# A change to a kernel

A Trainium2 kernel in raw Bass. Each change is traced through the code before it is run; then its result is given, and at the end why.

## The inputs

From the reference program:

~~~python
D_MODEL = 1024
BATCH = 1
SEQ = 256
DEPTH = 2
GRID_W = 64
CTX_LEN = 256
HEAD_DIM = 64
BLOCK = 128
WINDOW = 128
ROPE_BASE = 10000.0
NORM_EPS = 1e-6
NEG_INF = -1e30
N_BRANCH = 4
BRANCH_WIDTH = 256
RW_HEADS = 4
RW_WIDTH = RW_HEADS * HEAD_DIM
RW_DECAY_LORA = 64
RW_AAA_LORA = 64
RW_MV_LORA = 32
RW_GATE_LORA = 128
RW_GN_EPS = 64e-5
SW_HEADS = 4
SW_KV_HEADS = 2
MLA_HEADS = 4
MLA_NOPE = 64
MLA_ROPE = 32
MLA_V = 64
MLA_Q_RANK = 256
MLA_KV_RANK = 128
GA_HEADS = 4
GA_KV_HEADS = 2
D_FF = 3584
N_EXPERTS = 8
TOP_K = 2
D_FF_EXPERT = 3584
MOE_BLOCK = 128
IN_WIDTHS = (4 * RW_WIDTH,
             SW_HEADS * HEAD_DIM, SW_KV_HEADS * HEAD_DIM, SW_KV_HEADS * HEAD_DIM,
             MLA_Q_RANK, MLA_KV_RANK, MLA_ROPE,
             GA_HEADS * HEAD_DIM, GA_KV_HEADS * HEAD_DIM, GA_KV_HEADS * HEAD_DIM,
             N_BRANCH * D_MODEL)
kernel_name = 'hybrid_flow_backbone'
~~~

The reference program's inputs, by name, type and shape:

~~~text
x: float32 [1, 256, 1024]
c: float32 [1, 1024]
ctx: float32 [1, 256, 1024]
c_ctx: float32 [1024]
w_mod: float32 [2, 1024, 6144]
b_mod: float32 [2, 6144]
norm1: float32 [2, 1024]
norm2: float32 [2, 1024]
w_in: float32 [2, 1024, 6560]
w_branch: float32 [2, 4, 256, 1024]
w_out: float32 [2, 1024, 1024]
rw_mu: float32 [2, 2, 1024]
rw_w0: float32 [2, 2, 256]
rw_w1: float32 [2, 2, 256, 64]
rw_w2: float32 [2, 2, 64, 256]
rw_a0: float32 [2, 2, 256]
rw_a1: float32 [2, 2, 256, 64]
rw_a2: float32 [2, 2, 64, 256]
rw_v0: float32 [1, 256]
rw_v1: float32 [1, 256, 32]
rw_v2: float32 [1, 32, 256]
rw_g1: float32 [2, 256, 128]
rw_g2: float32 [2, 128, 256]
rw_k_k: float32 [2, 256]
rw_k_a: float32 [2, 256]
rw_r_k: float32 [2, 256]
rw_ln_w: float32 [2, 256]
rw_ln_b: float32 [2, 256]
sw_sink: float32 [2, 4]
mla_q_norm: float32 [2, 256]
mla_w_uq: float32 [2, 256, 384]
mla_kv_norm: float32 [2, 128]
mla_w_ukv: float32 [2, 128, 512]
ga_q_norm: float32 [2, 64]
ga_k_norm: float32 [2, 64]
ffn_w1: float32 [1, 1024, 3584]
ffn_w3: float32 [1, 1024, 3584]
ffn_w2: float32 [1, 3584, 1024]
moe_router: float32 [1, 1024, 8]
moe_w1: float32 [1, 8, 1024, 3584]
moe_w3: float32 [1, 8, 1024, 3584]
moe_w2: float32 [1, 8, 3584, 1024]
final_norm: float32 [1024]
~~~

## The kernel

This version passes the check below. Parts that the changes do not touch are left out, as marked.

~~~python
import numpy as np
import concourse.bass as bass
from concourse import mybir
from contextlib import ExitStack
P = 128
D = 1024
KD = D // P
CTX = 256
LAT = 256
TOK = CTX + LAT
DEPTH = 2
UW = 2048
# ... lines 13 to 18 left out
HD = 64
# ... lines 20 to 22 left out
PAIRS = FF // UC
SLOTS = 128
MOE_UNITS = 3 * PAIRS
AHEAD = 3
# ... lines 27 to 103 left out
IN_ORDER = (6, 7, 2, 3, 4, 5, 0, 1)
# ... lines 105 to 110 left out
        rows, cols = key
# ... lines 112 to 115 left out
    def tick(self, sem, *step):
        self.count[sem.name] = self.count.get(sem.name, 0) + 1
        self.marks[step] = (sem.name, self.count[sem.name])
        return sem, 1
# ... lines 120 to 125 left out
def backbone(nc, wstream, small, vecs, consts, router, xin, out, known):
# ... lines 127 to 129 left out
    with ctx:
# ... lines 131 to 162 left out
        es = sb("es", [P, 4])
        rs = sb("rs", [P, 4])
        bank = [ctx.enter_context(nc.psum_tensor(f"bank{i}", [P, TOK], F32)) for i in range(8)]
# ... lines 166 to 174 left out
        tick = book.tick
        by_name = {s.name: s for s in (unit_used, products, vectors, scalars, pooled)}
        def done(*step):
            name, value = book.known.get(step, ("products", 1))
            return by_name[name], value
        def T(i, n=1):
            return arena[:, i, :] if n == 1 else arena[:, i:i + n, :]
        def V(name, i=0, n=1):
            return vec[:, VEC[name] + i:VEC[name] + i + n]
        def C(name, n=128, at=0):
            return cn[:, CN[name] + at:CN[name] + at + n]
        def S(name, at=0, n=128):
# ... lines 187 to 260 left out
        acc = T(4, 4).rearrange("p a b -> p (a b)").rearrange("p (k t) -> p k t", k=KD)
        def part(name, shape, at):
            return nc.alloc_sbuf_tensor_at(name, shape, F32R, offset=at)
        def tile_at(i):
            return arena_at + 4 * TOK * i
        wh = part("weights_high", [P, 4, HALF], high_at)
        ring_low = part("weights_low", [P, RING, UW], ring_at)
        more = T(25, 12).rearrange("p a b -> p (a b)").rearrange("p (s w) -> p s w", s=MOE_RING - RING)
        more_low = part("more_weights_low", [P, MOE_RING - RING, UW], tile_at(25))
        def split_tiles(name, i, n=KD):
            return part(name, [P, n, TOK], tile_at(i))
        h_low = part("h_low", [P, KD, TOK], hT_at)
        h_parts = {"rwkv": (split_tiles("h_high_rwkv", 28), split_tiles("h_low_rwkv", 36)),
                   "attention": (split_tiles("h_high_attention", 28), split_tiles("h_low_attention", 36)),
                   "gates": (split_tiles("h_high_gates", 8), h_low),
# ... lines 276 to 283 left out
        more_high = part("more_weights_high", [P, UW], tile_at(37))
        def moe_high(q):
            a = q % AHEAD
            return more_high[:, :] if a == 2 else wh[:, 2 * a:2 * a + 2, :].rearrange("p a w -> p (a w)")
        def half_at(j):
            u, b = HALVES[j]
            return u, slice(b * HALF, (b + 1) * HALF)
        xh = part("tokens_high", [P, KD, SLOTS], tile_at(8))
        xl = part("tokens_low", [P, KD, SLOTS], tile_at(10))
        gh = part("hidden_high", [P, FT, SLOTS], tile_at(14))
# ... lines 294 to 302 stand in the diff
        def per_pass(s):
            return MOE_UNITS if s is moe_used else book.known.get(("pass", s.name), 1)
        def in_pass(i, *step):
            name, value = book.known.get(step, ("e_products", 1))
            s = by_name[name]
            return s, (i + 1) * per_pass(s) + value
        block = ctx.enter_context(nc.Block())
        @block.sync
        def _(sp):
# ... lines 312 to 329 left out
            with sp.Fori(1, EXPERTS * MOE_UNITS // MOE_RING) as i:
                for s in range(MOE_RING):
                    sp.wait_ge(moe_used, MOE_RING * i + (MOE_UNITS + s - MOE_RING + 1))
# ... lines 333 to 335 left out
            def load(first, j, q):
                s = q % MOE_RING
                sp.wait_ge(moe_used, j * MOE_UNITS + ((EXPERTS + 1) * MOE_UNITS + q - MOE_RING + 1))
                sp.dma_start(moe_slot(s)[0], wstream[first + q]).then_inc(moe_loaded[s], 16)
            def first_unit(j):
                e = sp.value_load(over_i[0:1, bass.ds(j + 1, 1)], min_val=0, max_val=EXPERTS - 1)
                return sp.snap(e * MOE_UNITS + DENSE_UNITS)
# ... lines 343 to 358 left out
        def _(pe):
            def mm(o, lhsT, rhs, first=True, last=True):
                return nc.tensor.matmul(o, lhsT, rhs, start=first, stop=last)
# ... lines 362 to 376 left out
            def project(o, w, stage, l, cols, width=P):
                high, low = h_parts[stage]
# ... lines 379 to 423 left out
            def project_two(o, stage, l, *steps):
                halves = [next_half() for _ in range(2)]
                high, low = h_parts[stage]
# ... lines 427 to 433 left out
            def rwkv_in(l):
                if l:
                    project_two(bank[0:2], "rwkv", l, *(("f product", l, t) for t in IN_ORDER[0:2]))
                for i, t in enumerate(IN_ORDER):
                    if i >= 2 * l:
                        j, *w = next_half()
                        if i >= 4:
                            pe.wait_ge(*done("f0", l, IN_ORDER[i - 4]))
# ... lines 442 to 473 left out
            def second_decays(l):
                half_rows = slice(HD, 2 * HD)
                for j in range(2):
                    pe.wait_ge(*done("f0", l, IN_ORDER[4 + j]))
# ... lines 478 to 494 left out
            def kk_spread(l):
                pe.wait_ge(*done("kk scale", l))
# ... lines 497 to 510 left out
            def turn_v(l):
                pe.wait_ge(*done("v", l, 1))
                for c in range(NCH):
# ... lines 514 to 518 left out
                    if c % 2:
                        ins.then_inc(*tick(products, "v turned", l, c // 2))
# ... lines 521 to 525 left out
            def across(o, to, left, right, of):
                for h in range(4):
                    ins = mm(o[to, h * HD:(h + 1) * HD], left[of, h, :], right[of, h, :])
                return ins
# ... lines 530 to 562 left out
            def carry_across(l, m):
                first, second = ends(groups[m][0])
                pe.wait_ge(*done("W", l, m))
                for p in range(2):
# ... lines 567 to 570 left out
                    ins.then_inc(*tick(products, "u across product", l, m, p))
            def carry_state(l, m):
                d, c = groups[m]
                for p in range(2):
                    pe.wait_ge(*done("u across", l, m, p))
# ... lines 576 to 588 left out
            def carry_y(l, m):
                d, c = groups[m]
                if c * CH >= lo(l):
                    from_u, from_v = AR2_of[m % 2]
                    for p in range(2):
                        pe.wait_ge(*done("u across", l, m, p))
# ... lines 595 to 612 left out
            def gram_blocks(l, n):
# ... lines 614 to 618 left out
                gram_across(l, n)
# ... lines 620 to 629 left out
            def gram_across(l, n):
                d, c = groups[n]
                first, second = ends(d)
                for q in range(2):
                    for p in range(2):
                        ins = mm(bank[2 + p][second, (4 + q) * HD:(5 + q) * HD], ar_of[d][rows(p), q, c, 0, second],
                                 bh(d, q)[rows(p), of_chunk(c, first)])
                ins.then_inc(*tick(products, "gram across", l, n))
# ... lines 638 to 641 left out
            def across_second(l, n):
                first, second = ends(groups[n][0])
                pe.wait_ge(*done("G2", l, n))
                pe.wait_ge(*done("FC", l, n))
                across(bank[3], first, FW[:, 0], FG_of[n % 2][:, 1], second).then_inc(*tick(products, "W product", l, n))
            def solve(l, n):
                d, c = groups[n]
# ... lines 649 to 663 stand in the diff
                    across_second(l, n - 1)
# ... lines 665 to 670 stand in the diff
                pe.wait_ge(*done("F1", l, n))
                four(bank[4][:, 256:512], D2[:, 0], FG[:, 0]).then_inc(*tick(products, "F2 product", l, n))
                if n >= 2:
                    pe.wait_ge(*done("group end", l, n - 2))
                if n == 0:
                    pe.wait_ge(*done("hats", l, 0, 1))
                    for j in range(2):
                        pe.wait_ge(*done("decay", l, 1, j))
                for q in range(2):
# ... lines 680 to 685 stand in the diff
                    for p in range(2):
                        ins = mm(bank[2 + p][:, 2 * q * P:2 * q * P + 2 * P], kh(d, q)[rows(p), cols],
                                 ar_of[d][rows(p), q, c, :, :])
                ins.then_inc(*tick(products, "gram k", l, n))
                if n:
                    carry_u(l, n - 1)
                else:
# ... lines 693 to 703 left out
                for i in range(4):
                    ins = nc.tensor.transpose(bank[2][:, i * P:(i + 1) * P],
                                              (bh(d, i) if i < 2 else kh(d, i - 2))[:, cols], C("ident"))
                ins.then_inc(*tick(products, "bk turned", l, n))
# ... lines 708 to 713 left out
                across(bank[3], second, FG[:, 0], EC[:, 1], second).then_inc(*tick(products, "FC product", l, n))
# ... lines 715 to 732 left out
            def attention_in(l):
# ... lines 734 to 740 left out
                def head_sum(j):
                    pe.wait_ge(*done("group end", l, 7))
                    mm(bank[4 + j][:, own_cols], C("heads"), T(Y_ + j)[:, own_cols]).then_inc(*tick(products, "y sum", l, j))
# ... lines 744 to 795 left out
                def values(b):
# ... lines 797 to 800 left out
                    high, low = h_parts["attention"]
# ... lines 802 to 851 left out
            def attention(l):
# ... lines 853 to 880 left out
                def head(n):
                    br, q, nk, _, hs = pairs[n]
                    for s in range(2):
                        pe.wait_ge(*done("turned", l, n, s))
# ... lines 885 to 894 left out
                def turn(n):
                    for s in range(2):
                        pe.wait_ge(*done("probs", l, n, s))
                        if n:
                            pe.wait_ge(*done("turned", l, n - 1, s))
# ... lines 900 to 1026 left out
            for i in range(4):
                for k in range(4):
                    ins = nc.tensor.transpose(bank[2 + i][:, k * P:(k + 1) * P],
                                              hT[:, i % 2 * 4 + k, CTX + i // 2 * P:CTX + (i // 2 + 1) * P], C("ident"))
                ins.then_inc(*tick(products, "tokens turned", i))
            pe.wait_ge(*done("picks"))
            mm(bank[6][:, 0:8], C("tri"), picked[:, 0, :])
            mm(bank[6][:, 8:16], C("ones"), picked[:, 0, :], True, False)
            mm(bank[6][:, 8:16], C("tri"), picked[:, 1, :], False, True)
            mm(bank[6][:, 16:24], C("ones"), picked[:, 0, :], True, False)
            mm(bank[6][:, 16:24], C("ones"), picked[:, 1, :], False, True).then_inc(*tick(products, "ranks"))
            def gather_tokens(b):
                for k in range(4):
                    for t in range(2):
                        ins = mm(bank[b][:, k * P:(k + 1) * P], ftm[:, t, (4 * b + k) * P:(4 * b + k + 1) * P],
                                 pm[:, 0, t, :], t == 0, t == 1)
# ... lines 1043 to 1049 stand in the diff
                    high, low = moe_high(q), moe_slot(q)[1]
                    for o, left, cols, first, _ in factors:
                        mm(o, left[0], high[:, cols], first, False)
                        mm(o, left[1], high[:, cols], False, False)
                    pe.wait_ge(*low_done)
                    for o, left, cols, _, last in factors:
                        ins = mm(o, left[0], low[:, cols], False, last)
                    return ins.then_inc(*tick(moe_used, "spent", q))
                book.again(moe_used)
                def turn_hidden(p):
                    pe.wait_ge(*in_pass(i, "hidden", p))
                    pe.wait_ge(*(in_pass(i, "hidden low", p - 2) if p >= 2 else in_pass(i - 1, "hidden low", PAIRS - 2 + p)))
                    for c in range(2):
                        ins = nc.tensor.transpose(bank[5 - 3 * (p % 2)][:, c * P:(c + 1) * P],
                                                  ghid[:, p % 2, c * P:(c + 1) * P], C("ident"))
                    ins.then_inc(*tick(e_products, "hidden turned", p))
                def scatter_last(g):
                    if g < 2:
                        pe.wait_ge(*in_pass(i - 1, "y kept", g))
                        pe.wait_ge(*in_pass(i - 1, "gathered low", g))
                    else:
                        pe.wait_ge(*in_pass(i, "added", g - 2))
                    scatter_rows(g).then_inc(*tick(e_products, "scattered", g))
                for p in range(PAIRS):
                    for b in range(2):
                        q = 2 * p + b
                        pe.wait_ge(*(in_pass(i, "high", q) if q >= AHEAD else in_pass(i - 1, "next high", q)))
                        if q == 0:
                            pe.wait_ge(*in_pass(i - 1, "gathered low", 1))
                        if b == 0:
                            pe.wait_ge(*(in_pass(i, "hidden", p - 2) if p >= 2 else in_pass(i - 1, "hidden", PAIRS - 2 + p)))
                        by_unit(q, [(bank[3 + p % 2][:], (xh[:, 4 * b + k, :], xl[:, 4 * b + k, :]),
                                     slice(k * TOK, (k + 1) * TOK), b == 0 and k == 0, b == 1 and k == 3)
                                    for k in range(4)],
                                in_pass(i, "low", q) if q >= AHEAD else in_pass(i - 1, "next low", q))
                    if p:
                        turn_hidden(p - 1)
                    if p == 1:
                        for g in range(2):
                            scatter_last(g)
# ... lines 1090 to 1100 stand in the diff
                    pe.wait_ge(*(in_pass(i, "added", 3) if b else in_pass(i, "gates kept")))
                    gather_tokens(b).then_inc(*tick(e_products, "gathered", b))
                for q in range(PAIRS):
                    if q == 0:
                        pe.wait_ge(*in_pass(i - 1, "y kept", 0))
                        pe.wait_ge(*in_pass(i - 1, "y kept", 1))
                        pe.wait_ge(*in_pass(i, "hidden low", PAIRS - 3))
                    if q >= PAIRS - 2:
                        pe.wait_ge(*in_pass(i, "hidden low", q))
                    pe.wait_ge(*in_pass(i, "high", 2 * PAIRS + q))
                    by_unit(2 * PAIRS + q,
                            [(bank[6 + n][:], (gh[:, 2 * q + c, :], gl[:, 2 * q + c, :]),
                              slice(c * D + n * 512, c * D + n * 512 + 512), q == 0 and c == 0, q == PAIRS - 1 and c == 1)
                             for c in range(2) for n in range(2)], in_pass(i, "low", 2 * PAIRS + q))
# ... lines 1115 to 1118 left out
            pe.sem_inc(moe_used, MOE_UNITS)
            pe.wait_ge(*done("tokens kept", 3))
            pe.wait_ge(*done("first picked"))
            for b in range(2):
                gather_tokens(b).then_inc(*tick(products, "first gathered", b))
# ... lines 1124 to 1131 left out
            for g in range(4):
                if g >= 2:
                    pe.wait_ge(*done("last added", g - 2))
                else:
                    pe.wait_ge(*in_pass(again + (EXPERTS - 1), "y kept", g))
                    pe.wait_ge(*in_pass(again + (EXPERTS - 1), "gathered low", g))
# ... lines 1138 to 1142 left out
        def _(act):
            act.dma_start(cn[:, 0:FIRST_CN], consts[:, 0:FIRST_CN]).then_inc(const_loaded, 16)
            def f(o, i, func, **kw):
                return nc.scalar.activation(o, i, func, **kw)
            def own():
                act.wait_ge(scalars, book.reached(scalars))
            def root(o, i, scale, eps, *step):
                f(o, i, ACT.Sqrt, scale=scale, bias=eps).then_inc(*tick(scalars, *step))
# ... lines 1151 to 1168 left out
            def h_high(stage, l, k, cols):
                high, _ = h_parts[stage]
                f(high[:, k, cols], hT[:, k, cols], ACT.Copy).then_inc(*tick(scalars, "h high", stage, l, k))
# ... lines 1172 to 1187 left out
            def weights_high(upto):
                while split[0] < upto:
# ... lines 1190 to 1195 left out
                    f(wh[:, j % 4, :], ring[:, u % RING, cols], ACT.Copy).then_inc(*tick(scalars, "weights high", j))
            act.wait_ge(vec_loaded, 16)
            f(csil[:, :, 0:2], V("c", 0, 16).rearrange("p (s k) -> p k s", s=2), ACT.Silu).then_inc(*tick(scalars, "silu c"))
            def mod_row(l, m, half, b):
                act.wait_ge(*done("mod row product", l, m))
                f(T(ROWS)[:, half * UC:(half + 1) * UC], bank[b][:, 0:UC], ACT.Copy).then_inc(*tick(scalars, "mod row", l, m))
# ... lines 1202 to 1227 left out
            for l in range(DEPTH):
# ... lines 1229 to 1234 left out
                def inner():
                    for n, (name, func, dst) in enumerate((("w1", ACT.Tanh, TH_), ("a1", ACT.Copy, AH_),
                                                           ("g1", ACT.Sigmoid, GH_), ("v1", ACT.Copy, VH_))[:3 + l]):
# ... lines 1238 to 1240 left out
                def decays(d):
                    for j in range(2):
                        act.wait_ge(*done("decay product", l, d, j))
                        f(X(d, LW_, j), bank[j if d else 4 + j][:], ACT.Sigmoid, bias=V("w0", l * 4 + d * 2 + j))\
                            .then_inc(*tick(scalars, "decay", l, d, j))
                def rates(d):
                    for j in range(2):
                        act.wait_ge(*done("rate product", l, d, j))
                        f(X(d, A_, j), bank[6 + j][:], ACT.Sigmoid, bias=V("a0", l * 4 + d * 2 + j))\
                            .then_inc(*tick(scalars, "rate read", l, d, j))
                def exps(d, j):
# ... lines 1252 to 1256 left out
                    f(ar_of[d][:, j, :, 0, :], by_chunk(excl[0]), ACT.Exp, scale=excl[1])
                    f(ar_of[d][:, j, :, 1, :], by_chunk(incl[0]), ACT.Exp, scale=incl[1])
                    f(X(d, TMP_, j), X(d, inv[0], j), ACT.Exp, scale=inv[1]).then_inc(*tick(scalars, "exps", l, d, j))
                    if j:
                        f(edec[:, d], half[:, d], ACT.Exp).then_inc(*tick(scalars, "chunk decay", l, d))
                def gates_up():
                    for j in range(2):
                        act.wait_ge(*done("g product", l, j))
                        f(T(G_ + j), bank[6 + j][:], ACT.Copy).then_inc(*tick(scalars, "g", l, j))
                    if l:
                        for j, tile in enumerate((GH_, VH_)):
                            act.wait_ge(*done("v product", l, j))
                            f(T(tile), bank[4 + j][:], ACT.Sigmoid, bias=V("v0", j)).then_inc(*tick(scalars, "v gate", l, j))
                for i, t in enumerate(IN_ORDER):
                    act.wait_ge(*done("f product", l, t))
                    if i in RAW_BEFORE:
                        act.wait_ge(*done("shift", l, IN_ORDER[RAW_BEFORE[i]]))
                    f(T(RAW[i]), bank[i % 4][:], ACT.Copy).then_inc(*tick(scalars, "f", l, t))
                    f(T(R_ + t), bank[i % 4][:], ACT.Copy, scale=mu0[:, t:t + 1]).then_inc(*tick(scalars, "f0", l, t))
# ... lines 1276 to 1281 stand in the diff
                    if i == 4:
                        act.wait_ge(*done("kk sum", l))
                        root(T(KDIR_)[:, 0:2 * CH], bank[4][:, 0:2 * CH], 1.0, V("eps_kk"), "kk root", l)
                        f(T(KDIR_ + 1).rearrange("p (g n) -> p g n", n=HD),
                          C("ident").rearrange("p (g n) -> p g n", n=16)[:, :, 0:1].to_broadcast([P, 2 * NCH, HD]),
                          ACT.Copy).then_inc(*tick(scalars, "spread", l))
# ... lines 1288 to 1292 left out
                def keep_tokens():
                    for i in range(2):
                        act.wait_ge(*done("v turned", l, i))
                        f(T(VT_ + i), bank[6 + i][:], ACT.Copy).then_inc(*tick(scalars, "v tokens", l, i))
                def carry_u1(m):
                    for p in range(2):
                        act.wait_ge(*done("u1 product", l, m, p))
                        f(u1[:, p], bank[6 + p][:, P:2 * P].rearrange("p (q v) -> p q v", q=2), ACT.Copy)\
                            .then_inc(*tick(scalars, "u1", l, m, p))
                def copy(o, i, name, n):
                    act.wait_ge(*done(name[1], l, n))
                    f(o, i, ACT.Copy).then_inc(*tick(scalars, name[0], l, n))
# ... lines 1305 to 1308 left out
                def across(n):
                    _, second = ends(groups[n][0])
                    act.wait_ge(*done("gram across", l, n))
                    for p in range(2):
                        ins = f(EC[second, 1, 2 * p:2 * p + 2], bank[2 + p][second, 256:384]
                                .rearrange("p (q t) -> p q t", q=2), ACT.Copy)
                    ins.then_inc(*tick(scalars, "C", l, n))
                def across_second(n):
                    first, _ = ends(groups[n][0])
# ... lines 1318 to 1334 stand in the diff
                    if n == 0:
                        act.wait_ge(*done("hats", l, 0, 1))
                    if n >= 2 and n != 5:
                        act.wait_ge(*done("state product", l, n - 2, 1))
                    f(bk_of[n % 2], bank[2][:], ACT.Copy).then_inc(*tick(scalars, "bk", l, n))
# ... lines 1340 to 1342 left out
                    if n < 7:
                        across(n + 1)
# ... lines 1345 to 1361 left out
                for j in range(2):
                    act.wait_ge(*done("y var", l, j))
                    root(T(Q_ + j)[:, cols], bank[6 + j][:, cols], 1.0 / HD, V("eps_gn"), "y root", l, j)
                weights_high(at + ATT_AT + 5)
                for j in range(2):
                    act.wait_ge(*done("y scaled", l, j))
                    f(T(Y_ + j)[:, cols], T(Y_ + j)[:, cols], ACT.Identity, scale=V("ln_w", 2 * l + j),
                      bias=V("ln_b", 2 * l + j)).then_inc(*tick(scalars, "y affine", l, j))
# ... lines 1370 to 1403 left out
                for h in range(4):
                    act.wait_ge(*done("q up", l, h))
                    f(T(QC + h)[0:96, cols], bank[4 + h][0:96, cols], ACT.Copy).then_inc(*tick(scalars, "q taken", l, h))
                taken(7)
                for h in range(4):
                    act.wait_ge(*done("k up", l, h))
                    f(T(KC + h)[0:HD, :], bank[4 + h][0:HD, :], ACT.Copy).then_inc(*tick(scalars, "k taken", l, h))
# ... lines 1411 to 1415 left out
                for h in range(4):
                    act.wait_ge(*done("roped", l, 4))
                    f(T(KC + h)[HD:96, :], T(KPE)[HD:96, :], ACT.Copy).then_inc(*tick(scalars, "kpe spread", l, h))
# ... lines 1419 to 1424 left out
                for i in range(2):
                    act.wait_ge(*done("v up", l, i))
                    f(T(VC + i), bank[6 + i][:], ACT.Copy).then_inc(*tick(scalars, "v taken", l, i))
                pairs, mods = pairs_of(l), ATTENTION_MODS[l]
                scale = [HD ** -0.5, 96 ** -0.5, HD ** -0.5]
# ... lines 1430 to 1442 left out
                def turned(n):
                    nk = pairs[n][2]
                    for s in range(2):
# ... lines 1446 to 1448 left out
                        f(T(PTB + s)[:, 0:nk], bank[4 + s][:, 0:nk], ACT.Copy).then_inc(*tick(scalars, "turned", l, n, s))
# ... lines 1450 to 1472 left out
                def y_part(y):
                    act.wait_ge(*(done("branch a", l, y) if y < 2 else done("head out", l, len(pairs) - 1, 1)))
                    f(y_high[y // 4][:, y % 4, cols], T(y)[:, cols], ACT.Copy).then_inc(*tick(scalars, "y high", l, y))
                def m_part(k):
                    act.wait_ge(*done("merged", l, k // 2 * 8 + 6 + k % 2))
                    f(m_high[:, k, cols], T(MT + k)[:, cols], ACT.Copy).then_inc(*tick(scalars, "m high", l, k))
                for n in range(32):
# ... lines 1480 to 1482 left out
                    f(T(SG + n % 8)[:, cols], bank[n % 4][:, cols], ACT.Sigmoid).then_inc(*tick(scalars, "gate", l, n))
# ... lines 1484 to 1494 left out
                if l == 0:
                    weights_high(at + FFN_AT + 4)
                    for t in range(FT):
# ... lines 1498 to 1500 left out
                        f(T(28 + t % 2), bank[t % 4][:], ACT.Silu).then_inc(*tick(scalars, "silu", l, t))
                        weights_high(at + FFN_AT + t // 2 * 4 + (5 if t % 2 == 0 else 8))
                    for k in range(FT):
# ... lines 1504 to 1507 left out
                        f(hid_high[:, k % 4, :], T(k), ACT.Copy).then_inc(*tick(scalars, "hidden high", l, k))
            for q in range(AHEAD):
                act.wait_ge(moe_loaded[q], 16)
                f(moe_high(q), moe_slot(q)[0], ACT.Copy).then_inc(*tick(scalars, "first high", q))
            for i in range(4):
                act.wait_ge(*done("tokens turned", i))
                f(ftm[:, i // 2, i % 2 * 512:i % 2 * 512 + 512], bank[2 + i][:], ACT.Copy)\
                    .then_inc(*tick(scalars, "tokens kept", i))
            act.wait_ge(*done("top two"))
            f(topd[:], topd[:], ACT.Exp).then_inc(*tick(scalars, "top exp"))
            def expert_pass(i):
                def keep(o, src, after, *name):
                    act.wait_ge(*in_pass(i, *after))
                    f(o, src, ACT.Copy).then_inc(*tick(e_scalars, *name))
                def high(q):
                    act.wait_ge(moe_loaded[q % MOE_RING], i * (16 * MOE_UNITS // MOE_RING) + 16 * (q // MOE_RING + 1))
                    act.wait_ge(*in_pass(i, "spent", q - AHEAD))
                    f(moe_high(q), moe_slot(q)[0], ACT.Copy).then_inc(*tick(e_scalars, "high", q))
                def next_high(q):
                    act.wait_ge(moe_loaded[q], (i + 1) * (16 * MOE_UNITS // MOE_RING) + 16)
                    act.wait_ge(*in_pass(i, "spent", MOE_UNITS - AHEAD + q))
                    f(moe_high(q), moe_slot(q)[0], ACT.Copy).then_inc(*tick(e_scalars, "next high", q))
                def keep_hidden(p):
# ... lines 1531 to 1536 stand in the diff
                    act.wait_ge(*(in_pass(i, "hidden", p - 2) if p >= 2 else in_pass(i - 1, "hidden", PAIRS - 2 + p)))
                    f(gact[:, p % 2, :], bank[3 + p % 2][:, 0:UC], ACT.Silu).then_inc(*tick(e_scalars, "silu", p))
# ... lines 1539 to 1546 stand in the diff
                for q in range(2 * PAIRS + AHEAD, MOE_UNITS):
                    high(q)
# ... lines 1549 to 1558 stand in the diff
                act.wait_ge(*done("first gathered", b))
                f(xh[:, 4 * b:4 * b + 4, :], bank[b][:].rearrange("p (k t) -> p k t", k=4), ACT.Copy)\
                    .then_inc(*tick(scalars, "first kept", b))
            own()
            act.sem_inc(e_scalars, per_pass(e_scalars))
            with act.Fori(0, EXPERTS) as i:
# ... lines 1565 to 1567 left out
            with act.If(again > 0):
                with act.Fori(0, again) as j:
                    book.again(e_scalars)
# ... lines 1571 to 1573 left out
        def _(dve):
# ... lines 1575 to 1580 left out
            def chain(ins):
                fresh[0] += 1
                ins.then_inc(*tick(vectors, "chain", fresh[0]))
                own()
            def gains(l, which, pair=None):
# ... lines 1586 to 1588 left out
                sc = modT[:, l, 24 * which + 8 + first:24 * which + 8 + first + count, :]
                g = V(("norm1", "norm2")[which], KD * l + first, count).unsqueeze(2).to_broadcast([P, count, 2])
                step(vx.scalar_tensor_tensor(gain[:, l, which, first:first + count], sc, 1.0, g, ALU.add, ALU.mult),
                     "gains", l, which, first // 2)
                if pair is None:
                    for other in range(1, KD // 2):
# ... lines 1595 to 1602 stand in the diff
                early = tag == ("n1", 0)
                if early:
                    gains(0, 0, 0)
                    gains(0, 0, 1)
                for k in range(KD + 4 if stage else KD):
                    if k >= 4 and stage:
# ... lines 1609 to 1616 left out
            def weights_low(upto):
                while split[0] < upto:
# ... lines 1619 to 1621 left out
                    dve.wait_ge(*done("weights high", j))
                    step(vx.tensor_tensor(ring_low[:, u % RING, cols], ring[:, u % RING, cols],
                                          wh[:, j % 4, :].bitcast(F32), ALU.subtract), "weights low", j)
            def h_low(stage, l, k, cols):
                high, low = h_parts[stage]
                dve.wait_ge(*done("h high", stage, l, k))
                step(vx.tensor_tensor(low[:, k, cols], hT[:, k, cols], high[:, k, cols].bitcast(F32), ALU.subtract),
# ... lines 1629 to 1632 left out
            def shift_weights(l):
                chain(vx.tensor_tensor(mu0[:], V("mu", 16 * l, 8), V("mu", 16 * l + 8, 8), ALU.add))
                chain(vx.tensor_scalar(mu0[:], mu0[:], -1.0, 1.0, ALU.mult, ALU.add))
                step(vx.tensor_scalar(omka[:], V("k_a", 2 * l, 2), -1.0, 1.0, ALU.mult, ALU.add), "shift weights", l)
            def features(l):
                at = LAYER_START[l]
                weights_low(at + 4)
                for i, t in enumerate(IN_ORDER):
                    dve.wait_ge(*done("f0", l, t))
# ... lines 1642 to 1661 left out
                    if i == 5:
# ... lines 1663 to 1673 left out
                        dve.wait_ge(*done("f product", l, IN_ORDER[6]))
# ... lines 1675 to 1706 left out
                    ins = vx.tensor_tensor_scan(s[:, cc], C("ones"), w[:, cc], 0.0, ALU.mult, ALU.add)
# ... lines 1708 to 1714 left out
            def rates(l, d, j):
                dve.wait_ge(*done("rate read", l, d, j))
                a, k = X(d, A_, j), X(d, KDIR_, j)
                chain(vx.tensor_scalar(k, a, V("k_a", 2 * l + j), omka[:, j:j + 1], ALU.mult, ALU.add))
                chain(vx.tensor_tensor(k, k, T(K_ + j), ALU.mult))
                if d == 1:
                    vx.tensor_tensor(T(KS_ + j), T(KS_ + j), k, ALU.add)
                chain(vx.tensor_tensor(a, a, T(KK_ + j), ALU.mult))
# ... lines 1723 to 1747 left out
            def carry_across(l, m):
                _, second = ends(groups[m][0])
                for p in range(2):
                    dve.wait_ge(*done("u across product", l, m, p))
# ... lines 1752 to 1789 left out
            def mask_blocks(l, n):
# ... lines 1791 to 1794 left out
                for p in range(2):
# ... lines 1796 to 1799 left out
                    vx.tensor_tensor(EC[:, 0, own_heads], x[:, 0], mask("far" + low, HD, 2), ALU.mult)                        .then_inc(*tick(vectors, "masked D", l, n))
                dve.wait_ge(*done("masked D", l, n))
# ... lines 1802 to 1922 left out
            def attention(l):
                pairs = pairs_of(l)
                scale = [HD ** -0.5, 96 ** -0.5, HD ** -0.5]
# ... lines 1926 to 1978 left out
            def merge(l):
                cols = slice(lo(l), TOK)
                at = LAYER_START[l]
                for y in range(KD):
                    weights_low(at + GATE_AT + y // 2 + 4)
                    dve.wait_ge(*done("y high", l, y))
                    step(vx.tensor_tensor(y_low[:, y, cols], T(y)[:, cols], y_high[y // 4][:, y % 4, cols].bitcast(F32),
                                          ALU.subtract), "y low", l, y)
                def m_low_part(k):
                    dve.wait_ge(*done("m high", l, k))
                    step(vx.tensor_tensor(m_low[:, k, cols], T(MT + k)[:, cols], m_high[:, k, cols].bitcast(F32),
                                          ALU.subtract), "m low", l, k)
# ... lines 1991 to 2005 left out
                    if cp == 3 and n % 8 < 6:
                        m_low_part(n % 8)
                m_low_part(6)
                m_low_part(7)
                weights_low(at + OUT_AT + 4)
                for t in range(KD):
                    dve.wait_ge(*done("out product", l, t))
                    residual(l, 1, t, bank[t % 4])
                    if t >= 2:
                        add_square(("n2", l), t - 1, cols)
                    weights_low(min(at + OUT_AT + t + 5, at + OUT_AT + KD))
                    if l == 0 and t >= KD // 2:
                        weights_low(at + FFN_AT + t - KD // 2 + 1)
            step(vx.memset(csil[:, :, 2:32], 0.0), "csil rest")
            dve.wait_ge(vec_loaded, 16)
            for l in range(DEPTH):
# ... lines 2022 to 2033 left out
                if l == 0:
# ... lines 2035 to 2043 left out
                    for k in range(FT):
                        weights_low(at + DOWN_AT + k + 1)
                        dve.wait_ge(*done("hidden high", l, k))
                        step(vx.tensor_tensor(hid_low[:, k, :], T(k), hid_high[:, k % 4, :].bitcast(F32), ALU.subtract),
# ... lines 2048 to 2058 left out
            for n, pick in enumerate((pick1, pick2)):
                chain(vx.reduce_max(top[:, n, :], logit[:], AX.X))
                chain(vx.tensor_tensor(pick[:], logit[:], top[:, n, :].unsqueeze(2).to_broadcast([P, 2, 8]), ALU.is_equal))
                for t in range(2):
                    ins = vx.tensor_tensor_scan(scan8[:, t, :], C("ones", 8), pick[:, t, :], 0.0, ALU.mult, ALU.add)
                chain(ins)
                chain(vx.scalar_tensor_tensor(pick[:], scan8[:], 1.5, pick[:], ALU.is_lt, ALU.mult))
                if n == 0:
                    chain(vx.scalar_tensor_tensor(logit[:], pick[:], NEG, logit[:], ALU.mult, ALU.add))
            step(vx.tensor_tensor(topd[:], top[:, 1, :], top[:, 0, :], ALU.subtract), "top two")
            step(vx.tensor_tensor(picked[:], pick1[:], pick2[:], ALU.add), "picks")
            vx.memset(pass_rank[:], -1.0)
            vx.memset(pass_gate[:], 0.0)
            chain(vx.memset(over_f[:], 0.0))
            def rest(q):
                raw, low = moe_slot(q)
                return vx.tensor_tensor(low, raw, moe_high(q).bitcast(F32), ALU.subtract)
            def pick_tokens(e):
                for t in range(2):
                    ins = vx.tensor_scalar(pm[:, 0, t, :], C("iota", SLOTS), pass_rank[:, t, bass.ds(e, 1)], None,
                                           ALU.is_equal)
                return ins
            dve.wait_ge(*done("first high", 0))
# ... lines 2082 to 2084 left out
            chain(vx.tensor_scalar(rank8[:], rank8[:], 1.0, None, ALU.subtract))
            chain(vx.tensor_copy(pass_rank[:, :, 0:EXPERTS], rank8[:]))
            step(pick_tokens(0), "first picked")
            for q in range(1, AHEAD):
                dve.wait_ge(*done("first high", q))
                rest(q)
            for b in range(2):
                dve.wait_ge(*done("first kept", b))
                step(vx.tensor_tensor(xl[:, 4 * b:4 * b + 4, :], bank[b][:].rearrange("p (k t) -> p k t", k=4),
                                      xh[:, 4 * b:4 * b + 4, :].bitcast(F32), ALU.subtract), "first low", b)
            own()
            dve.sem_inc(e_vectors, per_pass(e_vectors))
# ... lines 2097 to 2106 left out
            def count_over():
                chain(vx.tensor_tensor_scan(over[:, 1, :], C("ones", 8), over[:, 0, :], 0.0, ALU.mult, ALU.add))
# ... lines 2109 to 2120 left out
            def add_rows(g):
                rows_of = acc[:, 2 * g:2 * g + 2, :]
                return vx.tensor_tensor(rows_of, rows_of, bank[g % 2][:].rearrange("p (c t) -> p c t", c=2), ALU.add)
            def pick_gates(i):
                dve.wait_ge(*in_pass(i - 1, "gates turned"))
                for t in range(2):
                    ins = vx.tensor_scalar(pm[:, 1, t, :], C("iota", SLOTS), pass_rank[:, t, bass.ds(i, 1)],
                                           pass_gate[:, t, bass.ds(i, 1)], ALU.is_equal, ALU.mult)
                ins.then_inc(*tick(e_vectors, "gates picked"))
            def expert_pass(i, first=False):
                def low(q):
                    dve.wait_ge(*in_pass(i, "high", q))
                    rest(q).then_inc(*tick(e_vectors, "low", q))
                def add_last(g):
                    dve.wait_ge(*in_pass(i, "scattered", g))
                    add_rows(g).then_inc(*tick(e_vectors, "added", g))
                def hidden_low(p):
                    dve.wait_ge(*in_pass(i, "hidden kept", p))
                    vx.tensor_tensor(gl[:, 2 * p:2 * p + 2, :],
                                     bank[5 - 3 * (p % 2)][:, 0:LAT].rearrange("p (k t) -> p k t", k=2),
                                     gh[:, 2 * p:2 * p + 2, :].bitcast(F32), ALU.subtract)\
                        .then_inc(*tick(e_vectors, "hidden low", p))
                for p in range(PAIRS):
                    low(2 * p + AHEAD)
                    dve.wait_ge(*in_pass(i, "silu", p))
                    if p >= 2:
                        dve.wait_ge(*in_pass(i, "hidden turned", p - 2))
                    vx.tensor_tensor(ghid[:, p % 2, :], gact[:, p % 2, :], bank[3 + p % 2][:, UC:2 * UC], ALU.mult)\
                        .then_inc(*tick(e_vectors, "hidden", p))
                    low(2 * p + AHEAD + 1)
# ... lines 2151 to 2154 left out
                        add_last(2 * p - 1)
                    if p == 2:
                        pick_gates(i)
                    if first and 4 <= p < 4 + PASSES - EXPERTS:
                        expert_over(p - 4)
                    elif first and p == 3:
# ... lines 2161 to 2168 stand in the diff
                    vx.tensor_tensor(xl[:, 4 * b:4 * b + 4, :], bank[b][:].rearrange("p (k t) -> p k t", k=4),
                                     xh[:, 4 * b:4 * b + 4, :].bitcast(F32), ALU.subtract)\
                        .then_inc(*tick(e_vectors, "gathered low", b))
                for q in range(2 * PAIRS + AHEAD, MOE_UNITS):
                    low(q)
# ... lines 2174 to 2185 stand in the diff
            with dve.Fori(1, EXPERTS) as i:
                book.again(e_vectors)
                expert_pass(i)
            again = dve.value_load(over_i[0:1, 0:1], min_val=0, max_val=3)
            with dve.If(again > 0):
                with dve.Fori(0, again) as j:
                    book.again(e_vectors)
# ... lines 2193 to 2202 left out
            for k in range(KD):
                step(vx.scalar_tensor_tensor(hT[:, k, lat], xT[:, k, lat], V("final", k), T(NR["final"])[:, lat],
                                             ALU.mult, ALU.mult), "final", k)
    return {**book.marks, **book.known_next}
def layouts(x, ctx, c, c_ctx, w_mod, b_mod, norm1, norm2, w_in, w_branch, w_out, rw_mu, rw_w0, rw_w1, rw_w2,
# ... lines 2208 to 2239 left out
    def merge(l):
        gates = w_in[l].reshape(KD, P, -1)[:, :, 2464:]
# ... lines 2242 to 2371 left out
~~~

## The check

Each version is built for the chip and then run in the instruction-level simulator with its race detector on. The run must end, and the outputs must be finite and agree with the reference within bounds. A version can fail by a data race, a semaphore race, a deadlock, NaN or inf, wrong values, a read of memory that it has not written, or a refusal by the build. The simulator fills memory that was never written with NaN and refuses most reads of bytes that still belong to an earlier tile.

## Change 1, to the kernel above

~~~diff
--- before.py
+++ after.py
@@ -294,9 +294,11 @@
         gl = part("hidden_low", [P, FT, SLOTS], hT_at)
         gact = T(12).rearrange("p (a f) -> p a f", a=2)
         ghid = T(13).rearrange("p (a f) -> p a f", a=2)
-        ys = T(21, 2).rearrange("p a b -> p (a b)")
+        ys = part("y_rows_high", [P, D], tile_at(21))
+        yl = part("y_rows_low", [P, D], tile_at(41))
+        slot_gate = rs[:, 0:1]
         pm = T(23).rearrange("p (g t s) -> p g t s", g=2, t=2)
-        ptg = T(24)[:, 0:LAT]
+        ptg = part("slot_rows", [P, LAT], tile_at(24))
         e_products, e_scalars, e_vectors = sem("e_products"), sem("e_scalars"), sem("e_vectors")
         moe_used = sem("moe_used")
         by_name.update({s.name: s for s in (e_products, e_scalars, e_vectors, moe_used)})
@@ -649,15 +651,10 @@
                 first, second = ends(d)
                 FG = FG_of[n % 2]
                 cols = slice(c * CH, (c + 1) * CH)
-                if n == 0:
-                    for i in (6, 7):
-                        pe.wait_ge(*done("f0", l, IN_ORDER[i]))
-                    gram_across(l, 0)
-                else:
+                if n:
                     last_power(l, n - 1)
                     carry_u0(l, n - 1)
                 pe.wait_ge(*done("masked D", l, n))
-                pe.wait_ge(*done("C", l, n))
                 four(bank[4][:, 0:256], DD[:, 1], DD[:, 0])
                 four(bank[4][:, 256:512], DD[:, 0], DD[:, 1]).then_inc(*tick(products, "D2 product", l, n))
                 if n:
@@ -665,6 +662,9 @@
                     carry_u1(l, n - 1)
                 else:
                     second_rates(l)
+                    for i in (6, 7):
+                        pe.wait_ge(*done("f0", l, IN_ORDER[i]))
+                    gram_across(l, 0)
                 pe.wait_ge(*done("D2", l, n))
                 four(bank[5][:, 0:256], D2[:, 1], D2[:, 0])
                 four(bank[5][:, 256:512], D2[:, 0], D2[:, 1]).then_inc(*tick(products, "D4 product", l, n))
@@ -680,6 +680,7 @@
                     for p in range(2):
                         ins = mm(bank[p][:, q * P:(q + 1) * P], bh(d, q)[rows(p), cols], ar_of[d][rows(p), q, c, 1, :])
                 ins.then_inc(*tick(products, "gram r", l, n))
+                pe.wait_ge(*done("C", l, n))
                 if n:
                     pe.wait_ge(*done("W", l, n - 1))
                 for q in range(2):
@@ -1043,7 +1044,9 @@
                 return ins
             def scatter_rows(g):
                 for c in range(2):
-                    ins = mm(bank[g % 2][:, c * LAT:(c + 1) * LAT], ys[:, (2 * g + c) * P:(2 * g + c + 1) * P], ptg)
+                    cols = slice((2 * g + c) * P, (2 * g + c + 1) * P)
+                    mm(bank[g % 2][:, c * LAT:(c + 1) * LAT], ys[:, cols], ptg[:, :], True, False)
+                    ins = mm(bank[g % 2][:, c * LAT:(c + 1) * LAT], yl[:, cols], ptg[:, :], False, True)
                 return ins
             def expert_pass(i):
                 def by_unit(q, factors, low_done):
@@ -1090,11 +1093,13 @@
                     if p == 2:
                         for g in range(2, 4):
                             scatter_last(g)
-                    if p == 3:
+                    if p == 4:
                         pe.wait_ge(*in_pass(i, "gates picked"))
                         pe.wait_ge(*in_pass(i, "added", 2))
                         for t in range(2):
-                            ins = nc.tensor.transpose(bank[0][:, t * P:(t + 1) * P], pm[:, 1, t, :], C("ident"))
+                            mm(bank[0][:, LAT:LAT + 2], pm[:, 1, t, :], C("ones", 2), t == 0, t == 1)
+                        for t in range(2):
+                            ins = nc.tensor.transpose(bank[0][:, t * P:(t + 1) * P], pm[:, 0, t, :], C("ident"))
                         ins.then_inc(*tick(e_products, "gates turned"))
                 pe.wait_ge(*in_pass(i, "tokens picked"))
                 for b in range(2):
@@ -1276,6 +1281,8 @@
                     weights_high(min(at + i + 5, at + ATT_AT))
                     if i == 2:
                         inner()
+                    if i == 6:
+                        f(es[:, 3:4], V("eps"), ACT.Sigmoid)
                     if i == 3:
                         decays(0)
                         rates(0)
@@ -1318,17 +1325,16 @@
                     copy(FW[first, 1], by_head(3, 0, first), ("W", "W product"), n)
                 def solve(n):
                     _, second = ends(groups[n][0])
-                    if n == 0:
-                        across(0)
                     copy(D2, both_kinds(4), ("D2", "D2 product"), n)
                     if n:
                         across_second(n - 1)
                         carry_u1(n - 1)
                     else:
-                        rates(1)
+                        across(0)
                     act.wait_ge(*done("F1", l, n))
                     copy(DD, both_kinds(5), ("D4", "D4 product"), n)
                     if n == 0:
+                        rates(1)
                         keep_tokens()
                     copy(D8, by_head(4), ("D8", "D8 product"), n)
                     act.wait_ge(*done("bk turned", l, n))
@@ -1531,6 +1537,7 @@
                     keep(gh[:, 2 * p:2 * p + 2, :],
                          bank[5 - 3 * (p % 2)][:, 0:LAT].rearrange("p (k t) -> p k t", k=2), ("hidden turned", p),
                          "hidden kept", p)
+                f(es[:, 2:3], V("eps"), ACT.Silu)
                 for p in range(PAIRS):
                     high(2 * p + AHEAD)
                     act.wait_ge(*in_pass(i, "spent", 2 * p + 1))
@@ -1539,8 +1546,10 @@
                     high(2 * p + AHEAD + 1)
                     if p:
                         keep_hidden(p - 1)
-                    if p == 3:
-                        keep(ptg, bank[0][:, 0:LAT], ("gates turned",), "gates kept")
+                    if p == 4:
+                        act.wait_ge(*in_pass(i, "gates turned"))
+                        f(slot_gate, bank[0][:, LAT:LAT + 1], ACT.Copy)
+                        keep(ptg[:, :], bank[0][:, 0:LAT], ("gates turned",), "gates kept")
                 for b in range(2):
                     keep(xh[:, 4 * b:4 * b + 4, :], bank[b][:].rearrange("p (k t) -> p k t", k=4), ("gathered", b),
                          "gathered kept", b)
@@ -1549,10 +1558,12 @@
                     if q == 2 * PAIRS + AHEAD:
                         keep_hidden(PAIRS - 1)
                 for q in range(AHEAD):
-                    if q == AHEAD - 1:
-                        keep(ys[:, 0:512], bank[6][:], ("spent", MOE_UNITS - 1), "y kept", 0)
                     next_high(q)
-                act.wait_ge(*in_pass(i, "next high", AHEAD - 1))
+                act.wait_ge(*in_pass(i, "gates kept"))
+                for n in range(2):
+                    f(ys[:, n * 512:(n + 1) * 512], bank[6 + n][:], ACT.Copy, scale=slot_gate)\
+                        .then_inc(*tick(e_scalars, "y high", n))
+                act.wait_ge(*in_pass(i, "y high", 1))
                 f(es[:, 3:4], V("eps"), ACT.Copy)
                 book.known_next[("pass", e_scalars.name)] = book.reached(e_scalars)
             for b in range(2):
@@ -1595,8 +1606,9 @@
                         book.same(("gains", l, which, 0), ("gains", l, which, other))
             def scale_x(tag, cols, l=None, stage=None):
                 if tag == ("n2", 1):
-                    vx.memset(ys[:], 0.0)
-                    vx.memset(ptg, 0.0)
+                    vx.memset(ys[:, :].bitcast(F32), 0.0)
+                    vx.memset(yl[:, :].bitcast(F32), 0.0)
+                    vx.memset(ptg[:, :].bitcast(F32), 0.0)
                     chain(vx.memset(acc[:], 0.0))
                 dve.wait_ge(*done("root", tag))
                 chain(vx.reciprocal(T(NR[tag[0]])[:, cols], T(NR[tag[0]])[:, cols]))
@@ -2161,8 +2173,8 @@
                         count_over()
                     elif first and p == 4 + PASSES - EXPERTS:
                         step(vx.tensor_copy(over_i[:], over_f[:]), "over")
-                    if p == 5:
-                        dve.wait_ge(*in_pass(i - 1, "gathered", 1))
+                    if p == 7:
+                        dve.wait_ge(*in_pass(i, "gates turned"))
                         pick_tokens(i + 1).then_inc(*tick(e_vectors, "tokens picked"))
                 for b in range(2):
                     dve.wait_ge(*in_pass(i, "gathered kept", b))
@@ -2174,12 +2186,14 @@
                     if q == 2 * PAIRS + AHEAD:
                         hidden_low(PAIRS - 1)
                 for q in range(AHEAD):
-                    if q == AHEAD - 1:
-                        dve.wait_ge(*in_pass(i, "spent", MOE_UNITS - 1))
-                        vx.tensor_copy(ys[:, 512:1024], bank[7][:]).then_inc(*tick(e_vectors, "y kept", 1))
                     dve.wait_ge(*in_pass(i, "next high", q))
                     rest(q).then_inc(*tick(e_vectors, "next low", q))
-                dve.wait_ge(*in_pass(i, "next low", AHEAD - 1))
+                for n in range(2):
+                    dve.wait_ge(*in_pass(i, "y high", n))
+                    half_of = slice(n * 512, (n + 1) * 512)
+                    vx.scalar_tensor_tensor(yl[:, half_of], bank[6 + n][:], slot_gate, ys[:, half_of].bitcast(F32),
+                                            ALU.mult, ALU.subtract).then_inc(*tick(e_vectors, "y kept", n))
+                dve.wait_ge(*in_pass(i, "y kept", 1))
                 vx.memset(mx[:, 3:4], 0.0)
                 book.known_next[("pass", e_vectors.name)] = book.reached(e_vectors)
             expert_pass(0, True)
~~~

### Trace

**1. The hunks in order.**
- Layout: `ys` becomes an F32R part at tile 21. `yl` is new at tile 41, `slot_gate` is `rs[:, 0:1]`, and `ptg` is an F32R part at tile 24.
- PE `solve`: the `C` wait moves from before "D2 product" to before "gram k". For n = 0, `gram_across` moves after `second_rates`, with its two f0 waits.
- `scatter_rows`: two matmuls (high, low) per column half of bank 0/1.
- PE pass: the gates block moves from p = 3 to p = 4. It adds a matmul into `bank[0][:, 256:258]`, and the transposes now take `pm[:, 0]`.
- ACT features: a Sigmoid into `es[:, 3:4]` at i = 6.
- ACT `solve`: `across(0)` goes after the D2 copy, `rates(1)` after the D4 copy.
- ACT pass: a Silu into `es[:, 2:3]`; the `slot_gate` and `ptg` copies at p = 4; "y high" 0/1 from banks 6/7.
- DVE: three bitcast memsets; token picking at p = 7 after "gates turned"; `yl` with "y kept" 0/1.

**2. Space.** `gh` takes 28·128 = 3584 floats, tiles 14–20. `ys` takes 1024 floats, tiles 21–22, then `pm` 23 and `ptg` 24. The extra ring takes tiles 25–36 and `more_high` 2048 floats, tiles 37–40. `yl` then fills 41–42, and `split_tiles(..., 36)` shows the arena reaches tile 43. Nothing printed in the expert phase overlaps. Other tenants of 41–42 around the layer 1 "n2" memset are in omitted lines.

**3. Arithmetic.** Old: y times the transposed gated pick. New: `pm[:, 1]` against ones, K = 128 tokens, M = 128 slots, N = 2, gives each slot its gate. The two t trips use start on t = 0 and accumulate on t = 1. `ys` = rounded(y·gate), and `yl` = `bank*slot_gate - ys`. Scattering both through the 0/1 `ptg` gives the same sum. An empty slot gets gate 0, so it adds nothing.

**4. Does a later start in bank 0 spoil the gate column?** The pair at column 256 is finished before the transposes begin. The Trainium skill's PSUM page says `first_mm` clears bits, not data, so column 256 stays readable. In `scatter_rows`, half c = 0 gets both its matmuls before c = 1 starts, so no open sum loses its bits.

**5. Bank 0 ordering.** "gates turned" comes after `added 2`, the last DVE read of bank 0. Gathering waits `gates kept`, whose increment sits on the second ACT copy. The skill calls the ScalarE queue strict FIFO, and the gate copy ahead of it reads the same bank on the same queue. Bank 1 is held by the wait on `added 3`.

**6. Is `pm[:, 0]` still pass i's pick at p = 4?** `pick_tokens(i + 1)` now waits `in_pass(i, "gates turned")`, so the transposes finish first. The dropped wait was for the pass i-1 gather; that gather is earlier on PE than this tick. PE saw the picks through the pass i-1 "tokens picked" wait, or "first picked" for pass 0. `pick_gates` at p = 2 waits the previous "gates turned", which covers both readers of `pm[:, 1]`.

**7. Cycle in the pass?** PAIRS = 14, MOE_UNITS = 42. At p = 4 PE needs highs 8 and 9; ACT made high 9 and 10 at p = 3. ACT then takes highs 11 and 12 after spent 8 and 9, keeps hidden 3, and waits "gates turned". PE needs only "gates picked" (p = 2) and `added 2`. DVE reaches p = 7 later and waits a tick that does not need it. The first pass does `expert_over` at 4, 5, 6, and `pick_tokens(1)` at 7 precedes the PE "tokens picked" wait. No cycle.

**8. Banks 6/7 at the end.** The removed DVE wait was on spent 41. ACT's `next_high(2)` waits spent 42 - 3 + 2 = 41, then "y high" reads the banks. DVE reads bank 6 after "y high" 0, while ACT may read bank 7: different banks. PE's next down projection waits both "y kept" ticks.

**9. Reuse of `ys`, `yl`, `ptg`, `slot_gate`.** Scatters 0/1 run at p = 1 and 2/3 at p = 2; "gates turned" is later on PE. The ACT `ptg` write waits for it, and "y high" waits `gates kept`. `yl` follows "y high". The next `slot_gate` write follows that pass's "gates turned", before which PE waited both old "y kept" ticks, so DVE has finished reading it. Scatter 0 and 1 read columns 0–511, half 0; 2 and 3 come after g = 1 waited "y kept" 1. ACT waits its own "gates kept" before using the scale. In pass 0 the zeroed tiles are read after DVE's `own()` and `sem_inc`.

**10. Names and counts.** "y kept" is now ticked twice on e_vectors and "y high" twice on e_scalars; `in_pass` looks the semaphore up by name. Each engine waits its last new tick before the pass total is taken.

**11. Operand rules.** `scalar_tensor_tensor` has one PSUM tensor, one SBUF tensor and a [P, 1] scalar. Copy with a [P, 1] scale already appears with `mu0`. Both scatter operands are F32R, written by ACT or DVE under F32R. The exception is the zero memset through `bitcast(F32)`, whose acceptance by the builder is not shown.

**12. Moved `C` wait.** `C` protects `bank[2 + p][second, 256:384]` and the EC block. "gram k" overwrites those banks and now has the wait directly before it; FC reads EC later. The D2 and D4 products read DD and D2 only. For n = 0, could "D2 product" hit bank 4 while ACT still reads "v gate" 0? In `solve`, only "masked D" guards it now, and DVE's order between v and masking is in omitted lines. "D4 product" on bank 5 waits D2, which follows those ACT reads.

**13. ACT order at n = 0.** PE: D2 product, second rates, gram across, wait D2. ACT: D2 copy, C copy, wait F1, D4 copy, rates(1). `across(0)` needs only "gram across", issued before PE waits on D2. A cycle would need DVE to do its direction 1 rates before F1; that order is not printed. PE waits `decay 1`, not rates, before "gram r", so nothing printed closes it.

**14. Warm-up activations.** `es[:, 3:4]` at i = 6 of layer 1 follows layer 0 attention by many waits. Column 2 in the pass has no printed reader.

**15. Weighing.** No fault follows from the printed lines. The riskiest new access is the shared read of banks 6/7 with `slot_gate`; `in_pass(i, "y high", n)`, together with spent 41 in `next_high(2)`, closes it. Left open are the omitted DVE order around F1 and masked D, and the tenants of tiles 41–42. The forecast is a pass.

Verdict before the run: it passes the check (chance of passing: 75 in 100).

### Result

The version failed with a data race.

~~~text
PsumBankConflict: PSUM bank conflict (core 0): PE WRITE(bank3) and the earlier Activation READ(bank3) both use PSUM bank 3, partitions 0-31, and nothing orders them: the earlier instruction is Activation instruction #165 and engine PE is only synchronized with Activation instructions through #163.
Prior Instruction I-16155 : ACT Activation out=[dt.float32@arena_set+10624:[[22528, 64], [1, 128]]] in=[dt.float32@bank3_set+256:[[512, 64], [1, 128]], 0, 1, 0] func=ActivationFunctionType.Copy  update:S[scalars]++1
Current Instruction I-2339 :  PE Matmult wait:S[scalars]>=129 out=[dt.float32@bank3_set:[[512, 64], [1, 64]]] in=[dt.float32@arena_set+1454848:[[22528, 64], [1, 64]], dt.float32@arena_set+1461248:[[22528, 64], [1, 64]]] start_tensor_calc=True stop_tensor_calc=True tile_size=(64, 64) tile_position=(64, 0) 
~~~

## Trying a fix

The message sets a PE write of bank 3, partitions 0-63, columns 0-63, against Activation read #165 of bank 3, partitions 0-63, columns 256-383; PE is synchronized only through #163. The read fits `across(n)`, which ends with the `C` tick; the write fits `across_second(l, n - 1)`, whose `first` rows are likely the next group's `second` rows. Different columns still share bank and quadrants. ACT takes `across(n + 1)` at the end of `solve(n)`, while PE issues "W product" right after "D2 product". Moving the `C` wait down to "gram k" left that product unguarded. Step 12 considered only "gram k" and FC. A repair can put the `C` wait before `across_second` for n > 0. Waiting there keeps D2 early. Later PE work waits D2, which ACT copies after `C` when n > 0.

~~~diff
--- before.py
+++ after.py
@@ -659,4 +659,5 @@
                 four(bank[4][:, 256:512], DD[:, 0], DD[:, 1]).then_inc(*tick(products, "D2 product", l, n))
                 if n:
+                    pe.wait_ge(*done("C", l, n))
                     across_second(l, n - 1)
                     carry_u1(l, n - 1)
~~~

The added wait orders the bank 3 write after ACT's `C` copy. It cannot close a cycle: for n > 0, "gram across" is issued before this point, and the earlier kernel waited for the same tick even sooner. The wait at "gram k" still serves n = 0. What remains is a fault hidden later in the run: the tenants of tiles 41–42, `rs` as `slot_gate`, or the gate column in bank 0. The printed waits support a pass. Chance of passing: 80 in 100.

The patched version passed the check.

The run confirms the added wait: the race is gone and no later fault showed; the patched version was not run on a chip. It cures the fault and gives up only the overlap of the W product, and of the `carry_u1` work queued behind it, with ACT's "C" copies for n > 0. Before "D2 product" under `if n:` would also serve. "Step 12 considered only" is false: it also weighed "The D2 and D4 products". The message prints both accesses on partitions 0-63, so the halves coincide for the reported pair; whether they do for other groups rests on left-out lines (`ends` and `groups`).

## Why change 1 failed

The deciding rule is in the message and on the Trainium skill's PSUM page: two engines on one bank and quadrant collide even at disjoint columns. If the two accesses overlap on a chip, it raises `PSUM_COLLISION` and the read can be wrong. Before the change, `pe.wait_ge(*done("C", l, n))` ahead of "D2 product" protected the bank. For n = 0 no W product precedes "gram k".

The trace in hindsight. Step 12 went wrong by taking "gram k" for the next PE write that the `C` wait has to hold back. The kernel's listing shows `across_second(l, n - 1)` between the hunk with "D2 product" and the hunk with "D4 product", and its printed body writes `bank[3]` after waiting only on "G2" and "FC" of the older group. Listing every PE write between the old and the new place of the wait would have shown it.

Steps 5 and 9 let the "gates kept" increment also cover the `slot_gate` copy ahead of it on ScalarE. The kernel's "C" copies use the same form, with one increment on the last of two. Those steps stand. Step 15's finding of no fault falls with step 12; its count for banks 6/7, spent 41, is right.

To carry over. When a wait is moved later, list every instruction of that engine between its old and its new place, including those inside helper calls, and compare the PSUM banks and quadrants (not columns) and the SBUF bytes that they touch with those of the accesses the wait covers.
